# A change to a kernel

A Trainium2 kernel in raw Bass. Each change is traced through the code before it is run; then its result is given, and at the end why.

## The inputs

From the reference program:

~~~python
D_MODEL = 2048
BATCH = 1
SEQ = 512
DEPTH = 1
DEC_BATCH = 1
DEC_SEQ = 32
PAST_LEN = 256
CHUNK = 64
N_META = 16
MIX_WIDTH = D_MODEL
HEAD_DIM = 128
ATTN_WIDTH = MIX_WIDTH // 2
CONV_WIDTH = MIX_WIDTH - ATTN_WIDTH
N_HEADS = ATTN_WIDTH // HEAD_DIM
CONV_GROUP = 128
CONV_K = 3
D_FF = ((8 * D_MODEL // 3 + 255) // 256) * 256
IN_WIDTH = 3 * ATTN_WIDTH + 3 * CONV_WIDTH
SPLITS = [ATTN_WIDTH, 2 * ATTN_WIDTH, 3 * ATTN_WIDTH, 3 * ATTN_WIDTH + CONV_WIDTH, 3 * ATTN_WIDTH + 2 * CONV_WIDTH]
Q_BLOCK = 128
EPS = 1e-6
SB_SCALE = HEAD_DIM ** -0.5
kernel_name = "hymba_stickbreak_shortconv_stream_step"
_drawn_inputs = setup_inputs
def setup_inputs(seed: int = 0) -> dict:
    key = jax.random.key(seed)
    ks = jax.random.split(key, 20)
    f32 = jnp.float32
    def nrm(k, shape, scale):
        return jax.random.normal(k, shape, f32) * scale
    def gain(k, shape):
        return 1.0 + 0.05 * jax.random.normal(k, shape, f32)
    return {
        "x_prompt": nrm(ks[0], (BATCH, SEQ, D_MODEL), 1.0),
        "x_sample": nrm(ks[1], (DEC_BATCH, DEC_SEQ, D_MODEL), 1.0),
        "cache_k": nrm(ks[2], (DEPTH, DEC_BATCH, PAST_LEN, N_HEADS, HEAD_DIM), 1.0),
        "cache_v": nrm(ks[3], (DEPTH, DEC_BATCH, PAST_LEN, N_HEADS, HEAD_DIM), 1.0),
        "state_conv": nrm(ks[4], (DEPTH, DEC_BATCH, CONV_K - 1, CONV_WIDTH), 1.0),
        "meta": nrm(ks[5], (N_META, D_MODEL), 1.0),
        "w_in": nrm(ks[6], (DEPTH, D_MODEL, IN_WIDTH), D_MODEL ** -0.5),
        "w_out": nrm(ks[7], (DEPTH, MIX_WIDTH, D_MODEL), MIX_WIDTH ** -0.5),
        "conv_w": nrm(ks[8], (DEPTH, CONV_K, CONV_WIDTH), CONV_K ** -0.5),
        "g_pre_mix": gain(ks[9], (DEPTH, D_MODEL)),
        "g_post_mix": gain(ks[10], (DEPTH, D_MODEL)),
        "g_attn_out": gain(ks[11], (DEPTH, ATTN_WIDTH)),
        "g_conv_out": gain(ks[12], (DEPTH, CONV_WIDTH)),
        "g_pre_ffn": gain(ks[13], (DEPTH, D_MODEL)),
        "g_post_ffn": gain(ks[14], (DEPTH, D_MODEL)),
        "w_gate": nrm(ks[15], (DEPTH, D_MODEL, D_FF), D_MODEL ** -0.5),
        "w_up": nrm(ks[16], (DEPTH, D_MODEL, D_FF), D_MODEL ** -0.5),
        "w_down": nrm(ks[17], (DEPTH, D_FF, D_MODEL), D_FF ** -0.5),
    }
def setup_inputs(seed=0):
    import zlib
    import numpy as np
    out = dict(_drawn_inputs(seed))
    spreads = {}
    factors = {}
    for name, (base, spread) in spreads.items():
        noise = np.random.default_rng([zlib.crc32(name.encode()), seed]).standard_normal(out[name].shape)
        drawn = base * np.exp(spread * noise) if base else spread * noise
        out[name] = __import__('jax').numpy.asarray(drawn.astype(out[name].dtype))
    for name, factor in factors.items():
        out[name] = (out[name] * factor).astype(out[name].dtype)
    return out
~~~

## The kernel

This version passes the check below. Parts that the changes do not touch are left out, as marked.

~~~python
from contextlib import ExitStack
import concourse.bass as bass
from concourse import mybir
F32 = mybir.dt.float32
F32R = mybir.dt.float32r
ALU = mybir.AluOpType
ACT = mybir.ActivationFunctionType
P = 128
EPS = 1e-6
def build_layer(nc, x_prompt, x_sample, cache_k, cache_v, state_conv, meta, w_in, w_out, conv_w,
                g_pre_mix, g_post_mix, g_attn_out, g_conv_out, g_pre_ffn, g_post_ffn,
                w_gate, w_up, w_down,
# ... lines 13 to 27 left out
    DFF = w_gate.shape[2]
# ... lines 29 to 42 left out
    KH = KC // 2
    TH = (T - NMETA) // 2
    TL = 2 * TH
    FF = DFF // P
    STEPS = FF
    RING_T = 4
    B11, B21, T2, T3, T1, T4, B22 = range(7)
    A11, A12, S2, S3, S1, A22, S4 = range(7)
# ... lines 51 to 55 left out
    assert 2 * sum(KBS) == FF and KH == 8 and TL == T - NMETA and max(KBS) == 4
# ... lines 57 to 72 left out
    with ExitStack() as ctx:
# ... lines 74 to 77 left out
        def sem(name):
            return ctx.enter_context(nc.semaphore(name))
# ... lines 80 to 84 left out
        resid = misc[:, :].rearrange("p (c t) -> p c t", c=KC)
# ... lines 86 to 123 left out
        XS_AT = {A11: 0, A12: 2, S2: 1, S3: 3, S1: 4, A22: 5, S4: 6}
        xs = [sb_at(f"xs{x}", 17408 * XS_AT[x], [P, 2, KH, TH], F32R) for x in range(7)]
        s2_raw = sb_at("s2_raw", 69632, [P, KH, TH])
        s1_raw = sb_at("s1_raw", 112640, [P, KH, TH])
        second_panel = sb_at("second_panel", 104448, [P, KH, 2 * P])
        panels = [sb_at("panel0", 121856, [P, KH, 2 * P]), sb_at("panel1", 173056, [P, KH, 2 * P]),
                  sb_at("panel2", 181248, [P, KH, 2 * P])]
        t2_raw = sb_at("t2_raw", 130048, [P, KH, P])
        m1, u2, m7 = ([sb_at(f"{name}_{odd}", (at, at_odd)[odd], [P, TH]) for odd in range(2)]
                      for name, at, at_odd in (("m1", 134144, 171264), ("u2", 135232, 209024), ("m7", 170176, 136320)))
        t_hi = sb_at("t_hi", 137408, [P, RING_T, KH * P], F32R)
        t_lo = sb_at("t_lo", 153792, [P, RING_T, KH * P], F32R)
        h2_sq = [sb_at(f"h2_sq{t}", (0, 52224)[t], [P, KC, TH]) for t in range(2)]
        gate = sb_at("gate", 189440, [P, 4, TH])
        hid = sb_at("hid", 193792, [P, 7, TH])
# ... lines 139 to 141 left out
        HID_OF = {A11: 1, A12: 2, S2: 5, S3: 0, S1: 4, A22: 3, S4: 6}
        xd = sb_at("xd", 0, [P, XD, 2, max(KBS), TH], F32R)
        y_parts = [sb_at("y_left", 104448, [P, KH, TL]), sb_at("y_right", 189440, [P, KH, TL])]
# ... lines 145 to 151 left out
        def y_of(c):
            return y_parts[c // KH][:, c % KH, :]
        ff_scr = [nc.dram_tensor(f"ff_{part}_scr", (P, 7, FF // 2, TH), F32, kind="Internal").ap()
# ... lines 155 to 176 left out
        x_loaded = [[sem(f"x_loaded{j}_{h}") for h in range(3)] for j in range(QB + 1)]
# ... lines 178 to 236 left out
        bank_b_clear = sem("bank_b_clear")
        c_scaled = sem("c_scaled")
        u_ends = sem("u_ends")
        conv_step = sem("conv_step")
        ulast_turned = sem("ulast_turned")
        ulast_copied = sem("ulast_copied")
        conv_stored = sem("conv_stored")
        mix_hi = sem("mix_hi")
        mix_late = sem("mix_late")
        mix_split = [sem("mix_split0"), sem("mix_split1")]
        h_loaded = sem("h_loaded")
        scaled = sem("scaled")
        h2_made = sem("h2_made")
        h2_stored = sem("h2_stored")
        h2_squared = sem("h2_squared")
        out_copied = sem("out_copied")
# ... lines 253 to 258 stand in the diff
        second_loaded = sem("second_loaded")
        t_made = sem("t_made")
        tile_hi = sem("tile_hi")
        tile_lo = sem("tile_lo")
        product_done = sem("product_done")
        m1_copied = sem("m1_copied")
        u2_copied = sem("u2_copied")
        m7_copied = sem("m7_copied")
        c11_made = sem("c11_made")
        c22_made = sem("c22_made")
        c21_made = sem("c21_made")
        silu_made = sem("silu_made")
        c12_up = sem("c12_up")
        hid_made = sem("hid_made")
        hid_summed = sem("hid_summed")
        hid_rounded = sem("hid_rounded")
        hid_split = sem("hid_split")
        hid_stored = sem("hid_stored")
# ... lines 277 to 319 left out
        def rest_of_weights(phase, k, engine=nc.vector):
            t = tile_no(phase, k)
            engine.wait_ge(hi_ready, t + 1)
            engine.tensor_tensor(w_lo[:, k % SLOTS, :], raw_slot(k),
                                 w_hi[:, k % SLOTS, :].bitcast(F32), ALU.subtract).then_inc(lo_ready, 1)
# ... lines 325 to 341 left out
        LAST = STEPS - 1
        first_pair = [sum(KBS[:b]) for b in range(len(KBS) + 1)]
        PRE = 4
        def products_by(step, q):
            if step == 1 and q <= B21:
                return q + 3
            return 7 * step + q + (3 if step == 0 and q > B21 else 1)
        def ring(step, q):
            return 7 * step + q - (2 if step == 0 else PRE)
        def step_of(i):
            return (0, i + 2) if i < 5 else divmod(i + PRE, 7)
        def tokens_of(t):
            return slice(NMETA + t * TH, NMETA + (t + 1) * TH)
# ... lines 355 to 362 left out
        def tile_shape(step):
            return (KH, P) if step < STEPS else (KBS[(step - STEPS) // NQ], 2 * P)
# ... lines 365 to 376 left out
        def raw_tile(i):
            step, q = step_of(i)
            if q == T2:
                return t2_of(step)
            half, n = {B11: (0, 0), T1: (0, 0), T3: (0, 1), B21: (1, 0), T4: (1, 0), B22: (1, 1)}[q]
# ... lines 382 to 384 left out
        def step_bank(step, letter):
            return ps[:, 4 * (step % 2) + "acb".index(letter), 0:TH]
        def quarter(buf, t, n):
            return buf[:, ((1, 2), (0, 3))[t][n], :]
# ... lines 389 to 394 left out
        def _(sp):
            xp = x_prompt[0]
            def load_x(h):
                f = slice(x_parts[h] * P, x_parts[h + 1] * P)
                sp.dma_start(x_tok[0][0:NMETA, f], meta[:, f]).then_inc(x_loaded[0][h], 16)
                sp.dma_start(x_tok[0][NMETA:P, f], xp[0:P - NMETA, f]).then_inc(x_loaded[0][h], 16)
                for j in range(1, QB):
                    sp.dma_start(x_tok[j][:, f], xp[j * P - NMETA:(j + 1) * P - NMETA, f])\
                      .then_inc(x_loaded[j][h], 16)
                sp.dma_start(x_tok[QB][0:TAIL, f], xp[SEQ - TAIL:SEQ, f]).then_inc(x_loaded[QB][h], 16)
                sp.dma_start(x_tok[QB][TAIL:TAIL + TS, f], x_sample[0][:, f]).then_inc(x_loaded[QB][h], 16)
            def load(phase, k, src):
                t = tile_no(phase, k)
                if not known(t) or t >= 2:
                    sp.wait_ge(lo_ready, t - 1)
                dst = raw_slot(k).rearrange("p (k n) -> p k n", k=src.shape[-2])
                sp.dma_start(dst, src).then_inc(w_loaded[k % 2], 16)
# ... lines 412 to 431 left out
            for j in range(QB + 1):
                sp.wait_ge(x_loaded[j][2], 32 if j in (0, QB) else 16)
            for c in range(KC):
                if c in (8, 12):
                    load_first(c // 4)
                sp.wait_ge(h_left, c + 1)
                sp.wait_ge(h_right, c + 1)
                sp.dma_start(h_scr[:, c, :], h_ring[:, c % RING, :]).then_inc(h_stored[c % RING], 16)
# ... lines 440 to 452 left out
            sp.wait_ge(mixed, HEADS + GROUPS)
            sp.wait_ge(conv_stored, 32)
            sp.wait_ge(k_stored, 48 * HEADS)
            for j in range(2):
                sp.wait_ge(v_stored[j], 48 * HEADS // 2)
            for j in range(RING):
                sp.wait_ge(h_stored[j], 16 * (KC // RING))
            sp.dma_start(resid, h_scr).then_inc(h_loaded, 16)
# ... lines 461 to 464 left out
            def load_panel(step, half):
                _, loaded, _ = panel_of(step, half)
                if step < STEPS:
                    src = gate_up[step % 2][:, KH * half:KH * (half + 1), step // 2 * 2 * P:(step // 2 + 1) * 2 * P]
                else:
                    b, m = (step - STEPS) // NQ, (step - STEPS) % NQ
                    src = w_down_v[:, half, first_pair[b]:first_pair[b + 1], 4 * P * m:4 * P * (m + 1)]
                sp.dma_start(panel_view(step, half), src).then_inc(loaded, 16)
            sp.wait_ge(n1_ready, HEADS + GROUPS)
            load_panel(0, 0)
            sp.wait_ge(lo_ready, T_FF)
            load_panel(0, 1)
            def store_hidden(j):
                sp.wait_ge(hid_split, j + 1)
                for part, src in enumerate((hid_hi, hid_lo)):
                    sp.dma_start(ff_scr[part][:, :, j, :], src[:, :, :].bitcast(F32)).then_inc(hid_stored, 16)
            for step in range(1, ALL):
                if step == 1:
                    sp.wait_ge(tile_lo, ring(0, T1) + 1)
                elif step > 2:
                    sp.wait_ge(tile_lo, ring(step - 2, B22) + 1)
# ... lines 486 to 492 stand in the diff
                if step > 3 and step % 2 == 0 and step // 2 - 2 < FF // 2:
                    store_hidden(step // 2 - 2)
                if step == ALL - NQ + 1:
                    sp.wait_ge(product_done, 7 * (ALL - NQ))
                    sp.dma_start(h2_back[:, :, :], h_scr[:, :, LATE]).then_inc(h2_back_loaded, 16)
            for u in range(UNITS):
                g, j = u // (QB + 1), u % (QB + 1)
                n, f = rows_of(j), slice(4 * P * g, 4 * P * (g + 1))
                sp.wait_ge(y_made, u + 1)
                out = y_prompt[0][j * P:(j + 1) * P, f] if j < QB else y_sample[0][:, f]
                sp.dma_start(out, y_tok[0:n, j, f]).then_inc(y_stored, 16)
            sp.wait_ge(y_stored, 16 * UNITS)
        @block.tensor
        def _(pe):
            acts = (act_hi, act_lo)
            halves_of_tile = (list(range(TK // 2)), list(range(TK // 2, TK)))
            def chunk(phase, k, no, points, late=False):
                if not known(no) or no >= 2:
                    pe.wait_ge(chunk_copied, no - 1)
                out = (acc_late if late or phase[0] != PAIR_T else acc)[(k // 2) % 2]
# ... lines 513 to 734 left out
            def out_sums(t):
                for part, (x, added_up) in enumerate(((buf_g[:, tokens_of(t)], (sq_added, (KC - 1) * (t + 1))),
# ... lines 737 to 769 left out
            def pre_product(k):
                step, q = k // 2, k % 2
                pe.wait_ge(lo_ready, T_OUT + 4 * KC + k + 1)
                pe.wait_ge(xs_lo, 3 if q else 2)
                pe.wait_ge(out_copied, 2 * KC)
                hi, lo = (w[:, k, :].rearrange("p (k n) -> p k n", k=TK) for w in (w_hi, w_lo))
                for c in range(KH):
                    for w, part in ((hi, 0), (hi, 1), (lo, 0)):
                        mm = nc.tensor.matmul(step_bank(step, "ac"[q]), w[:, c, :], xs[q][:, part, c, :],
                                              start=c == 0 and w is hi and part == 0, stop=c == KH - 1 and w is lo,
# ... lines 780 to 795 left out
            def product(out, i, x, begins, ends):
                hi, lo = tile_of(t_hi, i), tile_of(t_lo, i)
                for k in range(KH):
                    for w, part in ((hi, 0), (hi, 1), (lo, 0)):
                        mm = nc.tensor.matmul(out, w[:, k, :], xs[x][:, part, k, :],
                                              start=begins and k == 0 and w is hi and part == 0,
                                              stop=k == KH - 1 and w is lo, skip_group_check=True)
                mm.then_inc(product_done, 1)
            xs_needed = {A11: 1, A12: 3, S2: 5, S3: 6, S1: 7, A22: 4, S4: 8}
            for step in range(STEPS):
                j = step // 2
                for q in range(7):
                    if step < 2 and q <= B21:
                        continue
                    i = ring(step, q)
                    pe.wait_ge(tile_lo, i + 1)
                    if step == 0:
                        pe.wait_ge(xs_lo, xs_needed[q])
                    if q == B11 and step >= 2:
                        pe.wait_ge(*((silu_made, 4 * j), (c12_up, j))[step % 2])
                    if q == B21 and step >= 2:
                        pe.wait_ge(c11_made, step - 1)
                    if q == T2:
# ... lines 819 to 823 left out
                    if q == T4:
                        pe.wait_ge(m7_copied, step + 1)
                    if q == B22:
                        pe.wait_ge(c22_made, step + 1)
                    product(step_bank(step, "acababa"[q]), i, q, q in (B11, B21, T3), True)
            for d in range(DSTEPS):
                b, m = d // NQ, d % NQ
                for q in range(7):
                    i = ring(STEPS + d, q)
# ... lines 833 to 836 left out
                    if d == 0:
                        if q == B11:
                            pe.wait_ge(silu_made, 4 * (STEPS // 2))
                        if q == B21:
                            pe.wait_ge(c21_made, STEPS - 1)
                        if q == T3:
                            pe.wait_ge(c12_up, STEPS // 2)
# ... lines 844 to 846 left out
                    in_y = {B11: 7 * (d - 1), B21: 7 * (d - 1) + 2, T2: 7 * d + 1, T3: 7 * (d - 1) + 6,
                            T1: 7 * d + 3, T4: 7 * d + 4, B22: 7 * d + 5}[q]
# ... lines 849 to 852 left out
                    for n in range(2):
                        for k in range(KBS[b]):
                            for w, part in ((hi, 0), (hi, 1), (lo, 0)):
                                mm = nc.tensor.matmul(out[:, n, :], w[:, k, n * P:(n + 1) * P], xd[:, slot, part, k, :],
                                                      start=q in (B11, B21, T3) and k == 0 and w is hi and part == 0,
# ... lines 858 to 895 left out
        def _(act):
# ... lines 897 to 913 left out
            def make_rstd(r):
                act.wait_ge(ms_ready, r + 1)
                if r:
                    out = rstd[:, tokens_of((r - 1) // 2)]
# ... lines 918 to 1091 left out
            def mix_high(c):
                act.wait_ge(first_used, 3 * end)
                act.wait_ge(mixed, c + 1)
                nc.scalar.copy(mx_hi[0][:, c, :], wide_c[:, c, tokens_of(0)]).then_inc(mix_hi, 1)
            def mix_high_late(g):
                act.wait_ge(chunk_done, 3 * end)
                nc.scalar.copy(mx_hi[1][:, 4 * g:4 * g + 4, :], wide_c[:, 4 * g:4 * g + 4, tokens_of(1)])\
# ... lines 1099 to 1117 left out
            def x_block(c0, n, t):
                return resid[:, c0:c0 + n, tokens_of(t)]
            def x_high(x, src, *ready, k=0, n=KH):
                act.wait_ge(*ready)
                nc.scalar.copy(xs[x][:, 0, k:k + n, :], src).then_inc(xs_hi, 1)
            def square_stream(t, g):
                act.wait_ge(h2_made, 4 * t + g + 1)
                h = x_block(4 * g, 4, t)
                A(h2_sq[t][:, 4 * g:4 * g + 4, :], h, ACT.Square).then_inc(h2_squared, 1)
                act.dma_start(h_scr[:, 4 * g:4 * g + 4, tokens_of(t)], h).then_inc(h2_stored, 16)
            act.wait_ge(mixed, end)
            for e in range(2 * KC):
# ... lines 1130 to 1149 left out
                if e == KC + 11:
                    x_high(A11, x_block(0, KH // 2, 0), x_normed, 2, n=KH // 2)
                if e == KC + 12:
                    x_high(A11, x_block(KH // 2, KH // 2, 0), x_normed, 2, k=KH // 2, n=KH // 2)
                if e == KC + 13:
                    x_high(A12, x_block(KH, KH, 0), x_normed, 4)
            for ahead in range(4 * KC + LEAD, OUT_T):
                round_weights((4, ahead // 4, T_OUT), ahead % 4)
            def tile_high(i):
# ... lines 1159 to 1161 left out
                if q in (B11, B21):
                    act.wait_ge(*panel_of(step, q)[1:])
                elif q != B22:
                    act.wait_ge(t_made, 4 * step + {T1: 1, T2: 2, T3: 3, T4: 4}[q])
# ... lines 1166 to 1170 left out
            tile_high(ring(0, T2))
            make_rstd(4)
            act.wait_ge(product_done, PRE)
            x_high(A22, x_block(KH, KH, 1), x_normed, 8)
            x_high(S2, s2_raw[:, :, :], s_made, 2)
# ... lines 1176 to 1178 left out
            def finish_gate(step, j):
                silu(quarter(gate, 1, 0), (c21_made, step + 1))
                act.wait_ge(product_done, products_by(step, B22))
                A(quarter(gate, 0, 1), step_bank(step, "a"), ACT.Silu).then_inc(silu_made, 1)
            def copy_out(out, step, q, letter, made):
                act.wait_ge(product_done, products_by(step, q))
                if step >= 2:
                    if step % 2:
                        act.wait_ge(hid_made, step // 2)
                    else:
                        act.wait_ge({B11: c11_made, T2: c21_made, T3: c22_made}[q], step - 1)
                A(out[step % 2][:, :], step_bank(step, letter), ACT.Copy).then_inc(made, 1)
            def round_hidden(j):
                act.wait_ge(hid_summed, 4 * (j + 1))
                if j:
                    act.wait_ge(hid_stored, 32 * j)
                nc.scalar.copy(hid_hi[:, :, :], hid[:, :, :]).then_inc(hid_rounded, 1)
            def load_hidden(i):
                b, q = i // 7, i % 7
                act.wait_ge(hid_stored, 32 * first_pair[b + 1])
# ... lines 1199 to 1202 left out
            def load_hidden_after(step, q):
                first = []
                if step == LAST:
                    first = {0: (0, 1), 1: (2, 3), 2: (4, 5), 3: (6,)}.get(q, ())
                elif step == STEPS + 1 and 0 <= q < 5:
                    first = (7 + q,)
                for i in first:
                    act.wait_ge(product_done, 7 * LAST + i // 2 + 1)
                    load_hidden(i)
                d = step - STEPS
                if d >= 0 and d % NQ == NQ - 1 and 0 <= q < 7:
                    i = d // NQ * 7 + q + XD
                    if i < 7 * len(KBS):
                        act.wait_ge(product_done, 7 * step + q + 1)
                        load_hidden(i)
            for step in range(STEPS):
                is_gate, j = step % 2 == 0, step // 2
                if not is_gate:
# ... lines 1221 to 1231 stand in the diff
                if not is_gate and j:
                    round_hidden(j - 1)
                copy_out(u2, step, T2, "a", u2_copied)
                tile_high(ring(step, B22))
                load_hidden_after(step, 2)
# ... lines 1237 to 1243 stand in the diff
                load_hidden_after(step, 3)
                if step:
                    tile_high(ring(step + 1, B21))
                if is_gate:
                    silu(quarter(gate, 0, 0), (c11_made, step + 1))
                    silu(quarter(gate, 1, 1), (c22_made, step + 1))
                tile_high(ring(step + 1, T2))
            def scale_chunk(c):
                A(y_of(c), y_of(c), ACT.Copy, scale=cols[:, C_POSTFFN + c:C_POSTFFN + c + 1]).then_inc(y_scaled, 1)
            def square_chunks(d, n):
                for c in (4 * (d % NQ) + 2 * n, 4 * (d % NQ) + 2 * n + 1):
                    act.wait_ge(y_added, 7 * d + 6 + n)
                    square_row(y_of(c), y_sq[c % 2][:, :], y_squared, y_sq_added, c)
                    act.wait_ge(y_squared, c + 1)
                    scale_chunk(c)
            for d in range(DSTEPS):
                for q in range(3, 10):
                    if STEPS + d + q // 7 < ALL:
                        tile_high(ring(STEPS + d, q))
                    if d == 1 and q == 4:
                        round_hidden(FF // 2 - 1)
                    if q == 3:
                        load_hidden_after(STEPS + d - 1, 6)
                    else:
                        load_hidden_after(STEPS + d, q - 4)
                    if d > DSTEPS - NQ and q in (4, 6):
                        square_chunks(d - 1, q // 2 - 2)
            last = y_parts[1][:, LASTC - KH:, :]
            tokens = [slice(t * TH, (t + 1) * TH) for t in range(2)]
            load_log_table(3)
            act.wait_ge(y_added, 7 * DSTEPS - 2)
            A(y_sq_last[:, 2:4, tokens[1]], last[:, 2:4, tokens[1]], ACT.Square).then_inc(last_squared, 1)
            for c in (LASTC, LASTC + 1):
                act.wait_ge(y_added, 7 * DSTEPS - 1)
                square_row(y_of(c), y_sq[c % 2][:, :], y_squared, y_sq_added, c)
                act.wait_ge(y_squared, c + 1)
                scale_chunk(c)
            act.wait_ge(y_added, 7 * DSTEPS)
            A(y_sq_last[:, 2:4, tokens[0]], last[:, 2:4, tokens[0]], ACT.Square).then_inc(last_squared, 1)
# ... lines 1283 to 1299 left out
        def _(dve):
# ... lines 1301 to 1305 left out
            def copy_chunk(no, par, out, scale=None):
                dve.wait_ge(chunk_done, no + 1)
                if out is qT:
                    ins = V.scalar_tensor_tensor(out=in_halves(out[:, LATE]), in0=acc_late[par],
                                                 scalar=1.0 if scale is None else scale,
                                                 in1=in_halves(rstd[:, LATE]), op0=ALU.mult, op1=ALU.mult)
                else:
                    ins = V.tensor_tensor(in_halves(out[:, 0:T]), acc[par], in_halves(rstd[:, :]), ALU.mult)
                ins.then_inc(chunk_copied, 1)
            def mix(n, src, at_col):
                dve.wait_ge(norm_ready, n + 1)
                out = wide_c[:, bass.ds(n, 1), LATE].rearrange("p c t -> p (c t)")
                V.scalar_tensor_tensor(out=out, in0=src[:, LATE], scalar=column(at_col), in1=buf_e[:, LATE],
                                       op0=ALU.mult, op1=ALU.mult).then_inc(mixed, 1)
            def rest_of_squares(n):
                dve.wait_ge(sq_hi_ready, n + 1)
                V.tensor_tensor(sq_lo, buf_e[:, NMETA:TP], sq_hi.bitcast(F32), ALU.subtract)\
# ... lines 1323 to 1332 left out
            def softplus_rest(a):
                dve.wait_ge(sp_hi_ready, a + 1)
                V.tensor_tensor(sp_lo, relu, sp_hi.bitcast(F32), ALU.subtract).then_inc(sp_split, 1)
# ... lines 1336 to 1339 left out
            def conv(g):
                dve.wait_ge(u_ends, g + 1)
                taps = [column(g + C_CONVW + GROUPS * j) for j in range(3)]
                for j in range(3):
                    if j:
                        dve.wait_ge(conv_step, 4 * g + j)
                    for to, n, at_u in ((0, TP, 0), (TP, TS, TP + 2)):
                        x = uext[:, at_u + j:at_u + j + n]
                        if j == 0:
                            last = V.tensor_scalar(vT[:, to:to + n], x, taps[0], None, ALU.mult)
                        else:
                            last = V.scalar_tensor_tensor(out=vT[:, to:to + n], in0=x, scalar=taps[j],
                                                          in1=vT[:, to:to + n], op0=ALU.mult, op1=ALU.add)
                    last.then_inc(conv_step, 1)
                dve.wait_ge(conv_step, 4 * g + 3)
                V.tensor_tensor(vT[:, LATE], vT[:, LATE], qT[:, LATE], ALU.mult).then_inc(conv_step, 1)
            def conv_input(no, par, g):
                dve.wait_ge(chunk_done, no + 1)
                dve.wait_ge(c_scaled, g + 1)
                V.tensor_tensor(uext[:, 2:2 + HALF], acc[par][:, 0, :], kT[:, 0:HALF], ALU.mult)
                V.tensor_tensor(uext[:, 2 + HALF:2 + TP], acc[par][:, 1, 0:TP - HALF], kT[:, HALF:TP],
                                ALU.mult)
                V.tensor_tensor(uext[:, 4 + TP:4 + T], acc[par][:, 1, TP - HALF:HALF], kT[:, TP:T],
                                ALU.mult).then_inc(chunk_copied, 1)
# ... lines 1364 to 1382 left out
            for c in range(KC):
# ... lines 1384 to 1387 left out
                V.scalar_tensor_tensor(out=act_lo[:, c, :], in0=h_ring[:, s, :], scalar=column(C_PREMIX + c),
                                       in1=act_hi[:, c, :].bitcast(F32), op0=ALU.mult,
                                       op1=ALU.subtract).then_inc(x_ready, 1)
# ... lines 1391 to 1393 left out
            def diagonals():
# ... lines 1395 to 1398 left out
                for j in range(QB + 1):
                    n = P if j < QB else TAIL + TS
                    ins = V.tensor_scalar(buf_e[0:n, j * P:j * P + n], ident[0:n, 0:n],
                                          sq_sums[0:n, 0, j:j + 1], None, ALU.mult)
# ... lines 1403 to 1446 left out
            def group(p, u, i, first_pair=False):
                last, g, no = HEADS - 1, i - HEADS, 3 * i
                begins = first_pair and u == 0
                for s in range(6):
# ... lines 1451 to 1469 left out
                    if s == 3:
                        copy_chunk(no + 1, (3 * u + 1) % 2, kT)
                        dve.wait_ge(chunk_copied, no + 2)
                        V.tensor_tensor(kT[:, 0:T], kT[:, 0:T], rstd[:, :], ALU.mult).then_inc(c_scaled, 1)
# ... lines 1474 to 1492 left out
            def mix_rest(c):
# ... lines 1494 to 1496 left out
                V.tensor_tensor(mx_lo[0][:, (c + 1) % KC, :], wide_c[:, c, tokens_of(0)], mx_hi[0][:, c, :].bitcast(F32),
                                ALU.subtract).then_inc(mix_split[1], 1)
            def mix_rest_late(g):
                dve.wait_ge(mix_hi, KC + g + 1)
                for c, n in ((4 * g, 4),) if g < 3 else ((12, 3), (15, 1)):
                    at = (c + 1) % KC
                    last = V.tensor_tensor(mx_lo[1][:, at:at + n, :], wide_c[:, c:c + n, tokens_of(1)],
                                           mx_hi[1][:, c:c + n, :].bitcast(F32), ALU.subtract)
# ... lines 1505 to 1516 left out
            def scale_mix(t, g):
# ... lines 1518 to 1520 left out
                mix_out = wide_c[:, 4 * g:4 * g + 4, tokens_of(t)]
                V.tensor_tensor(mix_out, mix_out, rstd[:, tokens_of(t)].unsqueeze(1).broadcast_to([P, 4, TH]), ALU.mult)\
                    .then_inc(scaled, 1)
            def add_mix(t, g):
                dve.wait_ge(scaled, 4 * t + g + 1)
                h = resid[:, 4 * g:4 * g + 4, tokens_of(t)]
                V.tensor_tensor(h, h, wide_c[:, 4 * g:4 * g + 4, tokens_of(t)], ALU.add).then_inc(h2_made, 1)
# ... lines 1528 to 1532 left out
            def normalize(t, c0, n):
                for c in range(c0, c0 + n):
                    x = resid[:, c, tokens_of(t)]
                    last = V.scalar_tensor_tensor(out=x, in0=x, scalar=column(c + C_PREFFN), in1=rstd[:, tokens_of(t)],
                                                  op0=ALU.mult, op1=ALU.mult)
                last.then_inc(x_normed, 1)
            def x_rest(x, made, block, k=0, n=KH):
                dve.wait_ge(xs_hi, made)
                V.tensor_tensor(xs[x][:, 1, k:k + n, :], block, xs[x][:, 0, k:k + n, :].bitcast(F32), ALU.subtract)\
                    .then_inc(xs_lo, 1)
            def x_block(c0, t, k=0, n=KH):
                return resid[:, c0 + k:c0 + k + n, tokens_of(t)]
            for e in range(2 * KC):
# ... lines 1546 to 1553 left out
                V.tensor_scalar(wide_c[:, n, tokens_of(t)], ps[:, n % 4, 0:TH], column(n + C_POSTMIX), None, ALU.mult)\
# ... lines 1555 to 1574 left out
                if e == KC + 12:
                    x_rest(A11, 1, x_block(0, 0, 0, KH // 2), n=KH // 2)
                if e == KC + 13:
                    x_rest(A11, 2, x_block(0, 0, KH // 2, KH // 2), k=KH // 2, n=KH // 2)
                if e == KC + 14:
                    x_rest(A12, 3, x_block(KH, 0))
            for ahead in range(4 * KC + LEAD, OUT_T):
                rest_of_weights((4, ahead // 4, T_OUT), ahead % 4)
            def tile_rest(i):
                dve.wait_ge(tile_hi, i + 1)
                V.tensor_tensor(tile_of(t_lo, i), raw_tile(i), tile_of(t_hi, i).bitcast(F32), ALU.subtract)\
                    .then_inc(tile_lo, 1)
            def combine(step, q):
# ... lines 1588 to 1592 left out
                if q == T2:
                    dve.wait_ge(*panel_of(step, 1)[1:])
                    dve.wait_ge(t_made, 4 * step + 1)
                if q == T4:
                    dve.wait_ge(t_made, 4 * step + 2)
                out, x, y = {T1: (b11, b12, b11), T2: (t2, b22, b11), T3: (b12, b22, b12), T4: (b21, b21, t2)}[q]
                V.tensor_tensor(out, x, y, ALU.subtract).then_inc(t_made, 1)
            a11, a21 = (x_block(0, t) for t in range(2))
            a12, a22 = (x_block(KH, t) for t in range(2))
            for g in range(-1, 4):
                if g + 1 < 4:
                    scale_mix(1, g + 1)
                if g >= 0:
                    add_mix(1, g)
            combine(0, T1)
            combine(0, T2)
            combine(0, T3)
            tile_rest(ring(0, T2))
            dve.wait_ge(rstd_ready, 5)
            dve.wait_ge(h2_stored, 16 * 8)
            for c in range(0, KC, 4):
                normalize(1, c, 4)
            dve.wait_ge(x_normed, 8)
            V.tensor_tensor(s1_raw[:, :, :], a21, a22, ALU.add).then_inc(s_made, 1)
            dve.wait_ge(product_done, PRE)
# ... lines 1618 to 1626 stand in the diff
                dve.wait_ge(product_done, products_by(step, B21))
                dve.wait_ge(m1_copied, step + 1)
                if step >= 2 and step % 2 == 0:
                    dve.wait_ge(hid_made, step // 2)
                V.tensor_tensor(sum_of(step, m1, 0, 0), step_bank(step, "c"), m1[step % 2][:, :], ALU.add)\
                    .then_inc(c11_made, 1)
            def c22(step):
                dve.wait_ge(product_done, products_by(step, T1))
                dve.wait_ge(m7_copied, step + 1)
                V.tensor_tensor(sum_of(step, m7, 1, 1), step_bank(step, "a"), m7[step % 2][:, :], ALU.add)\
                    .then_inc(c22_made, 1)
            def c21(step):
                dve.wait_ge(product_done, products_by(step, T4))
                dve.wait_ge(u2_copied, step + 1)
                V.tensor_tensor(sum_of(step, u2, 1, 0), step_bank(step, "b"), u2[step % 2][:, :], ALU.add)\
                    .then_inc(c21_made, 1)
            def times_gate(step):
                dve.wait_ge(product_done, products_by(step, B22))
                dve.wait_ge(silu_made, 4 * (step // 2 + 1))
                if step > 1:
                    dve.wait_ge(hid_stored, 32 * (step // 2))
                V.tensor_tensor(quarter(hid, 0, 1), step_bank(step, "a"), quarter(gate, 0, 1), ALU.mult)\
                    .then_inc(c12_up, 1)
            def times_gate_rest(step):
                dve.wait_ge(c21_made, step + 1)
                V.tensor_tensor(quarter(hid, 0, 0), m1[1][:, :], quarter(gate, 0, 0), ALU.mult)
                V.tensor_tensor(quarter(hid, 1, 1), m7[1][:, :], quarter(gate, 1, 1), ALU.mult)
                V.tensor_tensor(quarter(hid, 1, 0), u2[1][:, :], quarter(gate, 1, 0), ALU.mult).then_inc(hid_made, 1)
            d21, d11, d12, d22, s1, s2, s4 = (hid[:, h, :] for h in range(7))
            def hidden_sums(j):
                dve.wait_ge(hid_made, j + 1)
                V.tensor_tensor(s1, d21, d22, ALU.add).then_inc(hid_summed, 1)
                dve.wait_ge(hid_summed, 4 * j + 1)
                V.tensor_tensor(d21, d11, d21, ALU.subtract).then_inc(hid_summed, 1)
            def more_hidden_sums(j):
                V.tensor_tensor(s2, s1, d11, ALU.subtract).then_inc(hid_summed, 1)
                dve.wait_ge(hid_summed, 4 * j + 3)
                V.tensor_tensor(s4, d12, s2, ALU.subtract).then_inc(hid_summed, 1)
            def hidden_rest(j):
                dve.wait_ge(hid_rounded, j + 1)
                V.tensor_tensor(hid_lo[:, :, :], hid[:, :, :], hid_hi[:, :, :].bitcast(F32), ALU.subtract)\
                    .then_inc(hid_split, 1)
            for step in range(STEPS):
                after_up = step % 2 == 0 and step > 0
                tile_rest(ring(step, T3))
                combine(step, T4)
                if after_up:
                    times_gate(step - 1)
                if step == 0:
                    x_rest(S3, 6, a21)
                if step % 2 and step > 1:
                    hidden_sums(step // 2 - 1)
                tile_rest(ring(step, T1))
                if step % 2 and step > 1:
                    more_hidden_sums(step // 2 - 1)
                if step == 0:
                    x_rest(S1, 7, s1_raw[:, :, :])
                if after_up:
                    times_gate_rest(step - 1)
                tile_rest(ring(step, T4))
                if step:
                    c11(step)
                if step % 2 and step > 1:
                    hidden_rest(step // 2 - 1)
                tile_rest(ring(step, B22))
                if step == 0:
                    x_rest(S4, 8, a12)
                    dve.wait_ge(xs_lo, 8)
                    c11(step)
                if step:
                    tile_rest(ring(step + 1, B11))
                combine(step + 1, T1)
                c22(step)
                combine(step + 1, T2)
                if step:
                    tile_rest(ring(step + 1, B21))
                c21(step)
                combine(step + 1, T3)
                tile_rest(ring(step + 1, T2))
            def take_down(d, q):
                t, n, before = {B11: (0, 0, None), B21: (0, 0, B11), T2: (1, 0, None), T3: (1, 1, None),
                                T1: (1, 1, T3), T4: (1, 0, T2), B22: (0, 1, None)}[q]
                c = 4 * (d % NQ) + 2 * n
                y = y_parts[c // KH][:, c % KH:c % KH + 2, t * TH:(t + 1) * TH]
                dve.wait_ge(product_done, 7 * (STEPS + d) + q + 1)
                if d == KH // 4 and q == B11:
                    dve.wait_ge(hid_stored, 32 * (FF // 2))
                if before is not None:
                    dve.wait_ge(y_added, 7 * d + before + 1)
                elif d >= NQ:
                    dve.wait_ge(y_added, 7 * (d - NQ) + 7)
                if before is None and d < NQ:
                    V.tensor_copy(y, down_banks(d, q)).then_inc(y_added, 1)
                else:
                    V.tensor_tensor(y, down_banks(d, q), y, ALU.add).then_inc(y_added, 1)
            for d in range(DSTEPS):
                step = STEPS + d
                more = step + 1 < ALL
                if d:
                    take_down(d - 1, B22)
                if d == DSTEPS - 1:
                    dve.wait_ge(y_added, 7 * d)
                    V.memset(ps[:, 0, 0:QB + 1], 0.0).then_inc(sums_clear, 1)
                tile_rest(ring(step, T3))
                combine(step, T4)
                if d == 0:
                    times_gate(LAST)
                if d == 1:
                    hidden_sums(FF // 2 - 1)
                    more_hidden_sums(FF // 2 - 1)
                take_down(d, B11)
                tile_rest(ring(step, T1))
                if d == 0:
                    times_gate_rest(LAST)
                take_down(d, B21)
                tile_rest(ring(step, T4))
                take_down(d, T2)
                tile_rest(ring(step, B22))
                if d == 1:
                    hidden_rest(FF // 2 - 1)
                take_down(d, T3)
                if more:
                    tile_rest(ring(step + 1, B11))
                    combine(step + 1, T1)
                take_down(d, T1)
                if more:
                    combine(step + 1, T2)
                    tile_rest(ring(step + 1, B21))
                take_down(d, T4)
                if more:
                    combine(step + 1, T3)
                    tile_rest(ring(step + 1, T2))
            take_down(DSTEPS - 1, B22)
            dve.wait_ge(last_squared, 2)
            V.tensor_tensor(y_sq_last[:, 3, :], y_sq_last[:, 2, :], y_sq_last[:, 3, :], ALU.add).then_inc(last_added, 1)
            dve.wait_ge(rstd_ready, 6)
            for u in range(UNITS):
                g, j = u // (QB + 1), u % (QB + 1)
                n, f = rows_of(j), slice(4 * P * g, 4 * P * (g + 1))
                dve.wait_ge(h_copied, u + 1)
                dve.wait_ge(y_turned, u + 1)
                V.scalar_tensor_tensor(out=y_tok[0:n, j, f], in0=turned_bank(u, 1)[0:n, :], scalar=rstd_tok[0:n, j:j + 1],
                                       in1=y_tok[0:n, j, f], op0=ALU.mult, op1=ALU.add).then_inc(y_made, 1)
# ... lines 1770 to 1778 left out
        def _(pool):
            G = nc.gpsimd
            G.memset(neg1, -1.0).then_inc(const_ready, 1)
            G.memset(ident[:, :], 0.0).then_inc(pool_step, 1)
            pool.wait_ge(pool_step, 1)
            G.affine_select(out=ident[:, :], in_=ident[:, :], compare_op=ALU.not_equal, fill=1.0, base=0,
                            pattern=[[-1, P]], channel_multiplier=1).then_inc(const_ready, 1)
            pool.wait_ge(const_ready, 3)
            G.affine_select(out=tri_r[:, :], in_=neg1, compare_op=ALU.is_ge, fill=0.0, base=0,
# ... lines 1788 to 1791 left out
            def mask(buf, made, ready, heads):
                pool.wait_ge(x_squared, 2 * (QB + 1))
                pool.wait_ge(made, heads)
                for at_z, n, first in ((0, P, NMETA), (B1, P, 0), (B3, P, 0), (B2, P, 0), (BTT, TAIL, 0),
                                       (BNN, TS, 0)):
                    x = buf[0:n, at_z:at_z + n]
                    last = G.affine_select(out=x, in_=x, compare_op=ALU.is_gt, fill=0.0, base=first,
                                           pattern=[[1, n]], channel_multiplier=-1)
                last.then_inc(ready, 1)
            for heads in range(1, HEADS + 1):
                mask(relu, sp_made, sp_ready, heads)
                mask(soft, w_made, w_ready, heads)
            for c in range(TK):
                pool.wait_ge(mix_hi, c + 1)
                G.tensor_tensor(mx_lo[0][:, c + 1, :], wide_c[:, c, tokens_of(0)], mx_hi[0][:, c, :].bitcast(F32),
                                ALU.subtract).then_inc(mix_split[0], 1)
            for t in range(2):
                for c in range(KC - 1):
                    total, square = buf_g[:, tokens_of(t)], squares[c % 2][:, t * TH:(t + 1) * TH]
                    pool.wait_ge(sq_made, KC * t + c + 1)
                    if c == 0:
                        ins = G.tensor_copy(total, square)
                    else:
# ... lines 1815 to 1820 stand in the diff
        "g_pre_mix", "g_post_mix", "g_attn_out", "g_conv_out", "g_pre_ffn", "g_post_ffn",
        "w_gate", "w_up", "w_down"]
def kernel(**inputs):
    import numpy as _np
    import concourse.bacc as _bacc
    from concourse import mybir as _mybir
    from concourse.bass_utils import run_bass_kernel_spmd as _run
    arrays = {f"in_{n}_dram": _np.ascontiguousarray(inputs[n]) for n in _INS}
    nc = _bacc.Bacc("TRN2", target_bir_lowering=False, num_devices=1)
    args = [nc.dram_tensor(n, a.shape, _mybir.dt.from_np(a.dtype), kind="ExternalInput").ap()
            for n, a in arrays.items()]
    _, seq, d = inputs["x_prompt"].shape
    _, ts, _ = inputs["x_sample"].shape
    tp = inputs["meta"].shape[0] + seq
    depth, _, _, heads, hd = inputs["cache_k"].shape
    state = inputs["state_conv"].shape
# ... lines 1837 to 1844 left out
~~~

## The check

Each version is built for the chip and then run in the instruction-level simulator with its race detector on. The run must end, and the outputs must be finite and agree with the reference within bounds. A version can fail by a data race, a semaphore race, a deadlock, NaN or inf, wrong values, a read of memory that it has not written, or a refusal by the build. The simulator fills memory that was never written with NaN and refuses most reads of bytes that still belong to an earlier tile.

## Change 1, to the kernel above

~~~diff
--- before.py
+++ after.py
@@ -253,6 +253,7 @@
         h2_summed = sem("h2_summed")
         x_normed = sem("x_normed")
         s_made = sem("s_made")
+        s_pool = sem("s_pool")
         xs_hi = sem("xs_hi")
         xs_lo = sem("xs_lo")
         panel_loaded = [sem(f"panel_loaded{j}") for j in range(3)]
@@ -486,7 +487,7 @@
                 load_panel(step, 0)
                 if step == 1:
                     sp.wait_ge(xs_lo, 6)
-                    sp.wait_ge(s_made, 4)
+                    sp.wait_ge(s_pool, 2)
                 else:
                     sp.wait_ge(tile_lo, ring(step - 1, T1) + 1)
                 load_panel(step, 1)
@@ -1221,11 +1222,11 @@
                     finish_gate(step - 1, j)
                 tile_high(ring(step, T3))
                 if step == 0:
-                    x_high(S3, x_block(0, KH, 1), s_made, 3)
+                    x_high(S3, x_block(0, KH, 1), s_pool, 1)
                 copy_out(m1, step, B11, "a", m1_copied)
                 tile_high(ring(step, T1))
                 if step == 0:
-                    x_high(S1, s1_raw[:, :, :], s_made, 4)
+                    x_high(S1, s1_raw[:, :, :], s_pool, 2)
                 load_hidden_after(step, 0)
                 tile_high(ring(step, T4))
                 load_hidden_after(step, 1)
@@ -1237,7 +1238,7 @@
                 if step == 0:
                     act.wait_ge(tile_lo, ring(0, B22) + 1)
                     act.wait_ge(xs_lo, 7)
-                    x_high(S4, x_block(KH, KH, 0), s_made, 4)
+                    x_high(S4, x_block(KH, KH, 0), s_pool, 2)
                 copy_out(m7, step, T3, "b", m7_copied)
                 if step:
                     tile_high(ring(step + 1, B11))
@@ -1618,9 +1619,7 @@
             dve.wait_ge(s_made, 1)
             V.tensor_tensor(s2_raw[:, :, :], s1_raw[:, :, :], a11, ALU.subtract).then_inc(s_made, 1)
             x_rest(A22, 4, a22)
-            V.tensor_tensor(a21, a11, a21, ALU.subtract).then_inc(s_made, 1)
             x_rest(S2, 5, s2_raw[:, :, :])
-            V.tensor_tensor(a12, a12, s2_raw[:, :, :], ALU.subtract).then_inc(s_made, 1)
             def sum_of(step, up, t, n):
                 return up[1][:, :] if step % 2 else quarter(gate, t, n)
             def c11(step):
@@ -1815,6 +1814,11 @@
                         pool.wait_ge(sq_added, (KC - 1) * t + c)
                         ins = G.tensor_tensor(total, total, square, ALU.add)
                     ins.then_inc(sq_added, 1)
+            (a11, a21), (a12, _) = ([resid[:, c0:c0 + KH, tokens_of(t)] for t in range(2)] for c0 in (0, KH))
+            pool.wait_ge(s_made, 1)
+            G.tensor_tensor(a21, a11, a21, ALU.subtract).then_inc(s_pool, 1)
+            pool.wait_ge(s_made, 2)
+            G.tensor_tensor(a12, a12, s2_raw[:, :, :], ALU.subtract).then_inc(s_pool, 1)
             for c in range(LASTC + 2):
                 add_square(pool, y_sq_sum[:, :], y_sq[c % 2][:, :], y_squared, y_sq_added, c)
 _INS = ["x_prompt", "x_sample", "cache_k", "cache_v", "state_conv", "meta", "w_in", "w_out", "conv_w",
~~~

### Trace

1. The diff, in order.
   - A new semaphore `s_pool` is added.
   - SP, before `load_panel(1, 1)`: `s_made` 4 becomes `s_pool` 2.
   - ACT: `x_high(S3)` waits `s_pool` 1 (was `s_made` 3), and `x_high(S1)` waits `s_pool` 2 (was `s_made` 4).
   - ACT: `x_high(S4)` waits `s_pool` 2 (was `s_made` 4).
   - DVE: the two in-place operations on `a21` and `a12` are removed. `s_made` now ends at 2.
   - Pool: after the squares loop, `a21 = a11 - a21` behind `s_made` 1, and `a12 = a12 - s2_raw` behind `s_made` 2. Each increments `s_pool`.

2. Sizes. T = 16 + 512 + 32 = 560, so TH = 272 and KH = 8. One [P, 8, 272] fp32 block is 8704 bytes, and one `xs` buffer is 17408 bytes. `XS_AT` puts A11 at 0, S2 at 17408, A12 at 34816, S3 at 52224, S1 at 69632, A22 at 87040 and S4 at 104448..121856. `s2_raw` is 69632..78336 and `s1_raw` is 112640..121344. The high part of `xs[S1]` is therefore exactly the bytes of `s2_raw`, and `xs[S4]` covers `s1_raw`.

3. Operand legality and names on Pool. The operands are fp32 SBUF views of `resid` and `s2_raw`, with no PSUM operand. The Trainium skill (GPSIMD reference) bars PSUM and gives TENSOR_TENSOR on that engine as ordinary work. Names `a11, a21, a12` are bound locally from `resid` and `tokens_of`. Both operations take equal shapes [P, 8, 272], and each core stays on its own partitions. This closes.

4. Can Pool overwrite `a21` while its old value is still needed? The reader is `V.tensor_tensor(s1_raw[:, :, :], a21, a22, ALU.add).then_inc(s_made, 1)`, and Pool waits for that increment. The DMA copy of h2 was awaited by `dve.wait_ge(h2_stored, 16 * 8)` before the normalizing, and `dve.wait_ge(x_normed, 8)` precedes the sum. Both reach Pool through `s_made` 1. `a11` was normalized earlier and is only read. This closes.

5. Can Pool overwrite `a12` too early? Its old readers are `x_high(A12, ...)`, the third `xs_hi`, and `x_rest(A12, 3, ...)`, the third `xs_lo`. DVE waited for the former. PE's `pre_product` with q = 1 waits `xs_lo` 3, and DVE waits `product_done` PRE = 4 before it computes `s2_raw`. `s_made` 2 thus carries both, and it also guarantees that `s2_raw` is written. This closes.

6. Are the new values of `a21` and `a12` ordered for DVE? `x_rest(S3, 6, a21)` waits `xs_hi` 6, which ACT raises after `s_pool` 1. `x_rest(S4, 8, a12)` waits `xs_hi` 8, raised after `s_pool` 2. Counts of `xs_hi` run A11 twice, A12 3, A22 4, S2 5, S3 6, S1 7, S4 8, unchanged. This closes.

7. Semaphore counts and deadlock. `s_made` reaches 1 at `s1_raw` and 2 at `s2_raw`. ACT's `x_high(S2)` waits 2, and Pool waits 1 then 2. Pool's squares loop only consumes `sq_made`, whose sums are needed for `rstd_ready` anyway. `s_pool` has a single incrementing engine and reaches 2. No printed wait asks for `s_made` 3 or 4 any more. No cycle appears.

8. SP before `load_panel(1, 1)`: `xs_lo` 6 comes after DVE's residues for A22, S2 and S3, and `s_pool` 2 covers Pool's reads of `a11` and both writes. The old pair covered the same accesses. This closes.

9. `x_high(S1, s1_raw[:, :, :], s_pool, 2)` writes `xs[S1][:, 0, ...]`, bytes 69632..78336. Who still reads `s2_raw` there? There are three readers:
   - ACT's own `x_high(S2)`, issued earlier on ACT, with no printed ACT wait in between that shows it complete;
   - Pool's `a12` operation, done at `s_pool` 2;
   - DVE's `x_rest(S2, 5, s2_raw[:, :, :])`, which subtracts from `s2_raw`.

   What orders the third reader? Before the change, the `a12` operation stood after this `x_rest` on the same FIFO engine and gave `s_made` 4, so the wait for 4 included it. Now Pool's chain leaves DVE at `s_made` 2, which is raised before `x_rest(A22, 4, a22)` and `x_rest(S2, 5, ...)`.

10. ACT's other waits between `x_high(S2)` and `x_high(S1)`, run with numbers.
    - `tile_high(ring(0, T3))` is i = 1 and waits `t_made` 3, given by the three combines before the normalizing.
    - `x_high(S3)` waits `s_pool` 1.
    - `copy_out(m1, 0, B11, ...)` waits `product_done` of `products_by(0, B11)` = 1, already passed by the wait for PRE = 4.
    - `tile_high(ring(0, T1))` is i = 2 and waits `t_made` 1.
    - Then comes `s_pool` 2.

    None needs `xs_lo` 5. PE's T2 product does wait for `xs_lo` 5, but it would be `product_done` 5, and no printed ACT wait here asks for 5. Tiles 0 to 3 are the first use of the four ring slots, so slot reuse gives no reason for such a wait. Parts of `tile_high` and three lines after `x_high(S2)` are left out and are not guessed at.

11. Could the overlap happen in time? After `xs_hi` 5, DVE starts a residue of 2176 elements per partition. ACT first makes two tiles, S3 and a copy of m1, so DVE would usually finish first. That is timing only. If DVE lags, the low part of S2 is computed from the rounded `s1_raw`. The read of `s2_raw` by DVE and the write of the same bytes by ACT have no semaphore path between them, which is what a race detector looks for.

12. `x_high(S4)` writes 104448..113152, which meets `s1_raw` from 112640. `act.wait_ge(xs_lo, 7)` covers DVE's last read of `s1_raw`, in `x_rest(S1, 7, ...)`. `x_high(S3)` at 52224 meets `h2_sq[1]`, whose squares were consumed before `rstd_ready` 5, which is ahead of `s_made` 1. Both close.

13. Weighing. Arithmetic, counts and Pool's own accesses hold. A remaining fault is the lost ordering of step 9: ACT's S1 write over `s2_raw` against DVE's S2 residue read. It is present in the dependency graph on every schedule that the printed lines allow, so the expected first failure is a data race report, with numbers that would probably have come out right.

Verdict before the run: it fails with a data race (chance of passing: 7 in 100).

### Result

The version failed with a data race.

~~~text
RaceCondition: Single-core race (core 0)
WRITE(xs4_74) without proper synchronization with prior op READ(s2_raw_77) which is DVE instruction #586, but this WRITE is only synchronized with DVE instructions through #584.
Prior Instruction I-25037 : DVE TensorTensor wait:S[xs_hi]>=5 out=[dt.float32r@xs2_72_set+2176:[[4352, 128], [1, 2176]]] in=[dt.float32@s2_raw_77_set:[[2176, 128], [1, 2176]], dt.float32@xs2_72_set:[[4352, 128], [1, 2176]]] op=AluOpType.subtract  update:S[xs_lo]++1
Current Instruction I-21684 : ACT TensorCopy wait:S[s_pool]>=2 out=[dt.float32r@xs4_74_set:[[4352, 128], [1, 2176]]] in=[dt.float32@s1_raw_78_set:[[2176, 128], [1, 2176]]]  update:S[xs_hi]++1
~~~

## Trying a fix

Step 9 found this fault. In the message, `xs4_74` is `xs[S1]`, ACT's write behind `s_pool` 2; DVE #586 is the S2 residue read of `s2_raw_77`, while ACT is ordered only through #584. ACT must wait for that read's increment, `xs_lo` 5.

~~~diff
--- before.py
+++ after.py
@@ -1227,4 +1227,5 @@
                 tile_high(ring(step, T1))
                 if step == 0:
+                    act.wait_ge(xs_lo, 5)
                     x_high(S1, s1_raw[:, :, :], s_pool, 2)
                 load_hidden_after(step, 0)
~~~

DVE raises `xs_lo` to 5 on completing `x_rest(S2, 5, ...)`, whose only printed wait is `xs_hi` 5, already issued by ACT's `x_high(S2)`. So the new wait closes the race without a cycle, and `s_pool` 2 still covers Pool. Later `xs_lo` increments follow on DVE. S4 has `xs_lo` 7 and the panel load `xs_lo` 6. The remaining risk is a left-out reader that relied on `s_made` 4; it looks small. Chance of passing: 91 in 100.

The patched version passed the check.

The run confirms that `act.wait_ge(xs_lo, 5)` closes the reported race and that no further failure appears in the simulator; the patched version was not run on a chip. It cures the fault. It gives up only the overlap of ACT's S1 rounding with VectorE's S2 residue, which the old `s_made` 4 did not allow either; both moved subtractions stay on Pool. The printed code shows no other place to mend.

## Why change 1 failed

The deciding rule comes from the code and the message: before one engine writes over reused bytes, a semaphore path must order the write after the other engines' reads of them. Before the change, VectorE's queue order put the S2 residue ahead of the `a12` subtraction, so `s_made` 4 stood for both. The Trainium skill's architecture page calls unsynced access by independent engines a real hazard. A chip could compute S2's low part from rounded S1 data if VectorE lagged; how often is not run.

The trace in hindsight. Step 9 decided it, and step 10 showed that no other printed ACT wait supplied the order. What step 9 says of DVE's read holds, and so does step 10, as do the sizes of step 2 on which step 9 rests.

Step 10 left omitted lines open; the message settles that they supply no order for this read. The remark in step 11 that VectorE would usually finish first is timing, not run. The trace named no second fault, and the patched version showed none.

To carry over. When an operation moves to another engine with its own semaphore, list what its old increment also proved by queue order, and check each access that waited on that increment, a write over reused bytes among them, against the reads and writes left on the old engine.
